# A change to a kernel

A Trainium2 kernel in Tile. Each change is traced through the code before it is run; then its result is given, and at the end why.

## The inputs

From the reference program:

~~~python
D_MODEL = 1024
BATCH = 1
SEQ = 1024
DEPTH = 1
DEC_BATCH = 8
DEC_SEQ = 1
PAST_LEN = 8192
PAGE_SIZE = 128
N_META = 16
D_MIX = D_MODEL
HG_WIDTH = D_MIX // 2
HG_HEAD_DIM = 128
HG_HEADS = HG_WIDTH // HG_HEAD_DIM
HG_CHUNK = 64
SSM_WIDTH = D_MIX - HG_WIDTH
SSM_HEAD_DIM = 64
SSM_HEADS = SSM_WIDTH // SSM_HEAD_DIM
SSM_GROUPS = 2
SSM_STATE = 128
SSM_CHUNK = 128
CONV_WIDTH = 4
CONV_DIM = SSM_WIDTH + 2 * SSM_GROUPS * SSM_STATE
D_FF = 2816
D_IN_PROJ = 4 * HG_WIDTH + SSM_WIDTH + CONV_DIM + SSM_HEADS
SPLITS = (HG_WIDTH, 2 * HG_WIDTH, 3 * HG_WIDTH, 4 * HG_WIDTH,
          4 * HG_WIDTH + SSM_WIDTH, 4 * HG_WIDTH + SSM_WIDTH + CONV_DIM)
EPS = 1e-6
kernel_name = 'hymba_hgrn2_mamba2_macaron_step'
_drawn_inputs = setup_inputs
def setup_inputs(seed: int = 0) -> dict:
    key = jax.random.key(seed)
    ks = jax.random.split(key, 32)
    f32 = jnp.float32
    def nrm(k, shape, scale):
        return scale * jax.random.normal(k, shape, f32)
    L = DEPTH
    dt0 = jnp.exp(jax.random.uniform(ks[20], (L, SSM_HEADS), f32, math.log(1e-3), math.log(1e-1)))
    return {
        'x_prompt': nrm(ks[0], (BATCH, SEQ, D_MODEL), 1.0),
        'x_sample': nrm(ks[1], (DEC_BATCH, DEC_SEQ, D_MODEL), 1.0),
        'state_hgrn': nrm(ks[2], (L, DEC_BATCH, HG_HEADS, HG_HEAD_DIM, HG_HEAD_DIM), 0.3),
        'state_ssm': nrm(ks[3], (L, DEC_BATCH, SSM_HEADS, SSM_HEAD_DIM, SSM_STATE), 0.1),
        'state_conv': nrm(ks[4], (L, DEC_BATCH, CONV_WIDTH - 1, CONV_DIM), 1.0),
        'meta_tokens': nrm(ks[5], (N_META, D_MODEL), 1.0),
        'lb_logits': nrm(ks[6], (L + 1, HG_WIDTH), 0.5),
        'norm_ffn1': 1.0 + nrm(ks[7], (L, D_MODEL), 0.02),
        'w_ffn1_gate': nrm(ks[8], (L, D_MODEL, D_FF), D_MODEL ** -0.5),
        'w_ffn1_up': nrm(ks[9], (L, D_MODEL, D_FF), D_MODEL ** -0.5),
        'w_ffn1_down': nrm(ks[10], (L, D_FF, D_MODEL), D_FF ** -0.5),
        'norm_mix': 1.0 + nrm(ks[11], (L, D_MODEL), 0.02),
        'w_in': nrm(ks[12], (L, D_MODEL, D_IN_PROJ), D_MODEL ** -0.5),
        'hg_norm': 1.0 + nrm(ks[13], (L, HG_WIDTH), 0.02),
        'conv_w': nrm(ks[14], (L, CONV_WIDTH, CONV_DIM), CONV_WIDTH ** -0.5),
        'conv_b': nrm(ks[15], (L, CONV_DIM), 0.01),
        'dt_bias': dt0 + jnp.log(-jnp.expm1(-dt0)),
        'a_log': jnp.log(jax.random.uniform(ks[21], (L, SSM_HEADS), f32, 1.0, 16.0)),
        'd_skip': 1.0 + nrm(ks[16], (L, SSM_HEADS), 0.1),
        'ssm_norm': 1.0 + nrm(ks[17], (L, SSM_WIDTH), 0.02),
        'w_out': nrm(ks[18], (L, D_MIX, D_MODEL), D_MIX ** -0.5),
        'norm_ffn2': 1.0 + nrm(ks[19], (L, D_MODEL), 0.02),
        'w_ffn2_gate': nrm(ks[22], (L, D_MODEL, D_FF), D_MODEL ** -0.5),
        'w_ffn2_up': nrm(ks[23], (L, D_MODEL, D_FF), D_MODEL ** -0.5),
        'w_ffn2_down': nrm(ks[24], (L, D_FF, D_MODEL), D_FF ** -0.5),
        'norm_final': 1.0 + nrm(ks[25], (D_MODEL,), 0.02),
    }
def setup_inputs(seed=0):
    import zlib
    import numpy as np
    out = dict(_drawn_inputs(seed))
    spreads = {}
    factors = {'norm_ffn1': 4.262,
     'hg_norm': 8.0,
     'conv_b': 4.043,
     'ssm_norm': 5.452,
     'norm_ffn2': 8.0,
     'norm_final': 2.804}
    for name, (base, spread) in spreads.items():
        noise = np.random.default_rng([zlib.crc32(name.encode()), seed]).standard_normal(out[name].shape)
        drawn = base * np.exp(spread * noise) if base else spread * noise
        out[name] = __import__('jax').numpy.asarray(drawn.astype(out[name].dtype))
    for name, factor in factors.items():
        out[name] = (out[name] * factor).astype(out[name].dtype)
    return out
~~~

## The kernel

This version passes the check below. Parts that the changes do not touch are left out, as marked.

~~~python
import math
from contextlib import ExitStack
import concourse.bass as bass
import concourse.tile as tile
from concourse import mybir
from concourse.masks import make_identity
from concourse._compat import with_exitstack
F32 = mybir.dt.float32
F32R = mybir.dt.float32r
U8 = mybir.dt.uint8
AF = mybir.ActivationFunctionType
ALU = mybir.AluOpType
PSUM = bass.MemoryType.PSUM
DRAM = bass.MemoryType.DRAM
P = 128
D = 1024
KT = D // P
NM = 16
SEQ = 1024
TP = NM + SEQ
NS = 8
T = TP + NS
DFF = 2816
EPS = 1e-6
Q = T // 4
CHUNKS = [(0, 350), (350, 350), (700, 348)]
TO = T - NM
CHUNKS_O = [(NM, 344), (NM + 344, 344), (NM + 688, 344)]
CW = 350
SW = 1056
NH = 4
SLOTS = {"u": 30, "s": 8}
NC = 9
CT = [(128 * c, 128) for c in range(8)] + [(1024, 16)]
LEVELS = [1, 2, 4, 8, 16, 32, 64]
C_Q, C_F, C_I, C_G, C_Z, C_X, C_DT = 0, 512, 1024, 1536, 2048, 2560, 3584
class Pack:
    def __init__(self, K, tag="s"):
        self.K = K
        self.tag = tag
        self.left = 0
# ... lines 42 to 55 left out
class Core:
    def __init__(self, ctx, tc):
# ... lines 58 to 60 left out
        self.const = ent(tc.tile_pool(name="const", bufs=1))
        self.wsp = ent(tc.tile_pool(name="wsp", bufs=6))
        self.tmp = ent(tc.tile_pool(name="tmp", bufs=2))
        self.sml = ent(tc.tile_pool(name="sml", bufs=2))
        self.mis = ent(tc.tile_pool(name="mis", bufs=4, space=PSUM))
        self.dram = ent(tc.tile_pool(name="dr", bufs=1, space=DRAM))
# ... lines 67 to 72 left out
        self.T, self.Q = n, n // 4
# ... lines 74 to 80 left out
    def slot(self, tag, w=SW, dt=F32):
        t = self.big.tile([P, SW], dt, tag=tag, name=self.uid(tag), bufs=SLOTS[tag])
        return t[:, :w]
    def t(self, w=CW):
        t = self.tmp.tile([P, 2 * Q], F32, tag="t", name=self.uid("t"), bufs=9)
        return t[:, :w]
    def raw(self, w=512):
        t = self.tmp.tile([P, 512], F32, tag="r", name=self.uid("r"), bufs=8)
        return t[:, :w]
# ... lines 90 to 92 left out
    def psum(self):
        assert not self.pairs
        return self.acc.tile([P, 512], F32, tag="acc", name=self.uid("acc"))
    def psm(self):
        return self.mis.tile([P, 512], F32, tag="mis", name=self.uid("mis"))
    def pack(self, tag="s"):
        return Pack(self, tag)
    def ws(self, dt=F32R):
        return self.wsp.tile([P, 1024], dt, tag="ws", name=self.uid("ws"))
    def weights(self, ap):
        n, c = 512 // ap.shape[-1], ap.shape[-1]
        out = []
        for part in [ap[:, b] for b in range(ap.shape[1])] if len(ap.shape) == 4 else [ap[:, k : k + n] for k in range(0, ap.shape[1], n)]:
            raw = self.raw()
            self.nc.sync.dma_start(raw.rearrange("p (k c) -> p k c", k=n), part)
            out.append(self.split_w(raw))
        return [[t[:, 512 * i + k * c : 512 * i + k * c + c] for t in out for k in range(n)] for i in range(2)]
    def split_w(self, raw, t=None):
# ... lines 111 to 114 left out
    def split(self, src, hi, lo):
        self.nc.scalar.copy(hi, src)
        self.nc.vector.tensor_sub(lo, src, hi.bitcast(F32))
    def mm3(self, ps, whi, wlo, xhi, xlo, first, last, more=False):
        mm = self.nc.tensor.matmul
        mm(ps, whi, xhi, start=first, stop=False, skip_group_check=more)
        mm(ps, whi, xlo, start=False, stop=False, skip_group_check=more)
        mm(ps, wlo, xhi, start=False, stop=last, skip_group_check=more)
    def rstd(self, out, ps, w, after=None):
# ... lines 124 to 131 left out
        nc.scalar.activation(q, ps, AF.Ln, bias=self.eps)
        nc.scalar.activation(r, q, AF.Exp, scale=-0.5, bias=self.lna)
# ... lines 134 to 153 left out
    def __init__(self, K, h, spread=None):
        self.K, self.h, self.spread = K, h, spread
        self.rt = {}
        self.sq = {}
        self.newton = {}
# ... lines 159 to 162 left out
    def add(self, k, q):
        K = self.K
        hs = self.h[k][:, q * self.K.Q : q * self.K.Q + self.K.Q]
        if q not in self.sq:
            self.sq[q] = K.t(self.K.Q)
            self.an = K.nc.scalar.activation(self.sq[q], hs, AF.Square)
        else:
            t = K.t(self.K.Q)
            self.an = K.nc.scalar.activation(t, hs, AF.Square)
            K.nc.gpsimd.tensor_add(self.sq[q], self.sq[q], t)
    def begin(self, q, table=True):
        K = self.K
        if not self.spread and q // 2 not in self.rt:
            self.rt[q // 2] = K.t(2 * self.K.Q)
        ps = K.psm()
        K.nc.tensor.matmul(ps[:, :self.K.Q], K.ones[D], self.sq[q], start=True, stop=True)
        self.newton[q] = K.rstd(self.r(q), ps[:, :self.K.Q], self.K.Q, self.an if table else None)
# ... lines 180 to 185 left out
        K = self.K
        nc = K.nc
        ps = [K.psm()[:, :self.K.Q] for i in range(2)]
# ... lines 189 to 192 left out
        nc.scalar.activation(r, l, AF.Exp, scale=-0.5, bias=K.lna)
# ... lines 194 to 202 left out
    def __init__(self, K):
        self.K = K
        self.t = None
    def tile(self):
        if self.t is None:
            self.t = self.K.slot("u", self.K.T)
        return self.t
# ... lines 210 to 214 left out
    K.xhi, K.xlo = ([K.slot("u", T, F32R) for k in range(KT)] for i in range(2))
def plain_x(K, norm, wcol, q):
    cs = slice(q * K.Q, q * K.Q + K.Q)
# ... lines 218 to 227 left out
class Blocks:
    def __init__(self, K, half):
        self.K, self.half = K, half
        self.b, self.op = {}, {}
# ... lines 232 to 255 left out
def proj(K, wh, wl, evac, chunks=CHUNKS):
    for c0, w in chunks:
        ps = K.psum()[:, :w]
        for k in range(KT):
            K.mm3(ps, wh[k], wl[k], K.xhi[k][:, c0 : c0 + w], K.xlo[k][:, c0 : c0 + w], k == 0, k == KT - 1)
        evac(c0, w, ps)
def proj_first(K, units):
# ... lines 263 to 268 stand in the diff
        self.at = {}
    def before(self, i, fn):
        self.at.setdefault(max(i, 0), []).append(fn)
    def add(self, mm, post=None):
        self.steps.append((mm, post))
    def run(self):
        for i, (mm, post) in enumerate(self.steps):
            for fn in self.at.pop(i, ()):
                fn()
            mm()
            if post:
                post()
        for i in sorted(self.at):
            for fn in self.at[i]:
                fn()
class Left:
    def __init__(self, K, srcs, n):
        self.K, self.n = K, n
        self.srcs = dict(zip((1, 7, 4, 2), srcs))
        self.raw, self.w = {}, {}
    def load(self, p):
        self.raw[p] = self.K.raw(self.n * P)
        self.K.nc.sync.dma_start(self.raw[p].rearrange("p (k c) -> p k c", k=self.n), self.srcs[p])
# ... lines 292 to 302 left out
    def split(self, p):
        self.hi(p)
        self.lo(p)
    def plan(self, S, s0, late, sums):
        for ps, ds, fn in (
            ((1, 7, 4, 2), (-11, -11, -10, -10), self.load),
            ((5, 6, 7, 3), [d + sums for d in (-7, -7, -6, -5)], self.sum_),
            (ORDER, [2 * i - 4 + late for i in range(7)], self.hi),
            (ORDER, [2 * i - 3 + late for i in range(7)], self.lo),
        ):
            for p, d in zip(ps, ds):
                S.before(s0 + d, lambda p=p, fn=fn: fn(p))
def product(K, ps, w, op, n, first, last, more=False):
    for k in range(n):
        ks = slice(k * K.Q, k * K.Q + K.Q)
        wh, wl = (w[:, o + k * P : o + k * P + P] for o in (0, 512))
        K.mm3(ps, wh, wl, op[0][:, ks], op[1][:, ks], first and k == 0, last and k == n - 1, more)
class Unit:
    def __init__(self, K, w, ops, n, post):
        self.K, self.w, self.ops, self.n, self.post = K, w, ops, n, post
        self.ps = {}
    def bank(self, p, cs, mis):
        b = {2: 1, 3: 5, 4: 7}.get(p, p)
        if (b, cs) not in self.ps:
# ... lines 327 to 332 left out
    def step(self, S, p, c, cs, mis=False):
# ... lines 334 to 344 left out
def pair(K, S, wg, wu, f, ops, spread, hid, late_r, first=None):
# ... lines 346 to 350 left out
    left = Left(K, [wg[:, 0:4, fs], wu[:, 0:4, fs], wu[:, 4:8, fs], wg[:, 4:8, fs]], 4)
# ... lines 352 to 355 left out
    def times_r(n, i, cs, src=None):
# ... lines 357 to 359 left out
    def post(p, cs, b):
# ... lines 361 to 364 left out
        elif p == 2 and (f == 0 or wait and f == 1):
# ... lines 366 to 374 left out
            nc.vector.tensor_add(temp("g1", cs), b, temp("v", cs))
# ... lines 376 to 398 left out
        Unit(K, left.w, [o.op for o in ops], 4, post).both(S)
# ... lines 400 to 408 left out
    order = first(S, left)
# ... lines 410 to 414 left out
    cs = slice(0, 2)
# ... lines 416 to 421 left out
    def __init__(self, K):
        self.K = K
        self.d = {p: K.dram.tile([P, 2, FP, self.K.Q], F32, name=K.uid("hd")) for p in ORDER}
    def jobs(self, S, i, hid, e0, e1):
        K = self.K
# ... lines 427 to 447 left out
        K = self.K
        op = [{}, {}]
        def load(g, c):
            i, n = GROUPS[g]
            op[c][g] = K.slot("u", n * self.K.Q, F32R), K.slot("u", n * self.K.Q, F32R)
            K.nc.sync.dma_start(op[c][g][1].bitcast(F32), self.d[p][:, c, i : i + n].rearrange("p n t -> p (n t)"))
# ... lines 454 to 470 left out
        for _ in range(2):
# ... lines 472 to 475 left out
        def load():
            box.append(K.slot("u", K.T))
            nc.sync.dma_start(box[0], src(o))
# ... lines 479 to 482 left out
    def pieces(p, j, g, b, tag, late=0):
        i0, n = GROUPS[g]
        raw = {}
        def load(a):
            i, o = {11: (0, 0), 12: (1, 0), 21: (0, 1), 22: (1, 1)}[a]
            raw[a] = K.raw(n * P)
            nc.sync.dma_start(raw[a].rearrange("p (k c) -> p k c", k=n), wdv[:, 2 * i0 + i : 2 * (i0 + n) : 2, (2 * j + o) * P : (2 * j + o) * P + P])
# ... lines 490 to 568 left out
    with K.tc.manual_schedule(engines={E.PE, E.DVE, E.Activation, E.SP}):
# ... lines 570 to 586 left out
    K.ident = cst.tile([P, P], F32, name="ident")
    make_identity(nc, K.ident)
    K.ones = {}
    for n in (1, D):
        K.ones[n] = cst.tile([P, P], F32, name=f"ones{n}")
        nc.vector.memset(K.ones[n], 1.0 / n)
    K.eps = cst.tile([P, 1], F32, name="eps")
    nc.vector.memset(K.eps, EPS)
    K.lna = cst.tile([P, 1], F32, name="lna")
    nc.vector.memset(K.lna, -math.log(2.0) / 3.0)
def parameters(K, a):
    nc = K.nc
    rows = {"norm_mix": 8, "norm_ffn2": 8, "conv_w": 32, "conv_b": 8, "hg_norm": 4, "ssm_norm": 4, "lb_logits": 8}
# ... lines 600 to 607 left out
    first = K.const.tile([P, 8], F32, name="col1")
    K.col = K.const.tile([P, n - 8], F32, name="col")
    K.pc = {name: K.col[:, o - 8 : o - 8 + r] for name, (o, r) in off.items()}
    K.pc["norm_ffn1"] = first
    def columns(dst, src):
        m = src.shape[0]
        ps = K.psm()
        nc.tensor.transpose(ps[:, :m], src, K.ident[:m, :m])
        nc.vector.tensor_copy(dst, ps[:, :m])
    return lambda: columns(first, prm[:8, P : 2 * P]), lambda: columns(K.col, prm[: n - 8, :P])
# ... lines 618 to 624 stand in the diff
    for r in range(0, P, 32):
        nc.gpsimd.tensor_copy(K.mid[r : r + 32], K.ident[r : r + 32, r : r + 32])
    K.mask = {}
    for m in LEVELS[:5]:
        nb = 64 // m
# ... lines 630 to 632 left out
        nc.gpsimd.affine_select(fv, on, pattern=[[-2 * m, nb], [0, m]], compare_op=ALU.is_ge, fill=0.0, base=0, channel_multiplier=1)
        nc.gpsimd.affine_select(fv, fv, pattern=[[2 * m, nb], [0, m]], compare_op=ALU.is_ge, fill=0.0, base=m - 1, channel_multiplier=-1)
        u = cst.tile([P, 16], U8, name=f"mask{m}")
        for r in range(0, P, 32):
# ... lines 637 to 643 stand in the diff
    nc.scalar.activation(e[:, 0:8], e[:, 0:8], AF.Exp)
    nc.vector.tensor_add(e[:, 8:12], e[:, 0:4], e[:, 4:8])
    nc.vector.reciprocal(e[:, 8:12], e[:, 8:12])
    K.lb = cst.tile([P, 4], F32, name="lb")
    K.oml = cst.tile([P, 4], F32, name="oml")
    nc.vector.tensor_mul(K.lb, e[:, 0:4], e[:, 8:12])
    nc.vector.tensor_scalar(K.oml, K.lb, -1.0, 1.0, ALU.mult, ALU.add)
    K.dtb = K.st.tile([P, 8])
    nc.sync.dma_start(K.dtb, a["dt_bias"].to_broadcast([P, 8]))
    K.an = K.st.tile([P, 8])
# ... lines 654 to 656 left out
    K.dcol = K.st.tile([P, 4])
    for hf in range(2):
        nc.sync.dma_start(K.dcol[64 * hf : 64 * hf + 64, :], a["d_skip"].rearrange("l (j f) -> f l j", f=2)[hf].to_broadcast([64, 4]))
    K.sel16 = cst.tile([16, 8], F32, name="sel16")
# ... lines 661 to 668 left out
class Input:
    def __init__(self, K, a, wcol, ops, spread):
        self.K, self.wcol, self.ops, self.spread = K, wcol, ops, spread
        self.a = a
        self.raw = {}
        self.x = {}
        self.tiles = [(2 * Q * c + t0, min(P, 2 * Q - t0)) for c in range(2) for t0 in range(0, 2 * Q, P)]
        self.st = K.sml.tile([P, 3, 10], F32, tag="st0", name="st0", bufs=1)
        K.nc.vector.memset(self.st, 1.0)
        self.d = K.dram.tile([D, T], F32, name="xT")
    def load(self, *tiles):
        a = self.a
        parts = [(0, NM, a["meta_tokens"]), (NM, TP, a["x_prompt"][0]), (TP, T, a["x_sample"].rearrange("b s d -> (b s) d"))]
        for i in tiles:
            t0, n = self.tiles[i]
            self.x[i] = self.K.slot("s" if n == P else "u", w=D)[:n]
            for p0, p1, src in parts:
                r0, r1 = max(t0, p0), min(t0 + n, p1)
                if r0 < r1:
                    self.K.nc.sync.dma_start(self.x[i][r0 - t0 : r1 - t0], src[r0 - p0 : r1 - p0])
    def place(self, i):
        K = self.K
        t0, n = self.tiles[i]
        m = 4 if n == P else 8
        ps = {}
# ... lines 694 to 707 left out
        def raw(b):
            for q, cs, src in parts(b):
                K.nc.scalar.copy(self.raw_block(b, q)[:, :, cs], src)
        return scaled, raw
    def place_k(self, k):
        K = self.K
        ps = K.psm()
        for i in range(4):
            K.nc.tensor.transpose(ps[:, i * P : i * P + P], self.x[5 + i][:, k * P : k * P + P], K.ident)
        for q, c0, c1 in ((2, 0, Q), (3, Q, 4 * P)):
# ... lines 718 to 731 left out
        self.K.nc.scalar.activation(self.x[i], self.x[i], AF.Square, accum_out=self.st[:n, 0, i : i + 1])
# ... lines 733 to 738 left out
        K = self.K
        token_rstd(K, *(self.st[:, j] for j in range(3)))
        self.diag = K.slot("u", T)
        for i, (t0, n) in enumerate(self.tiles):
            K.nc.scalar.activation(self.diag[:, t0 : t0 + n], K.ident[:, :n], AF.Identity, scale=self.st[:, 1, i : i + 1])
    def spread_r(self, q):
        K = self.K
        ps = K.psm()[:, :Q]
# ... lines 747 to 754 left out
def token_newton(K, v, r, q):
# ... lines 756 to 759 left out
    nc.vector.tensor_scalar(q, q, -0.5, 1.5, ALU.mult, ALU.add)
    nc.vector.tensor_mul(r, r, q)
def ssm_project(K, a, o):
# ... lines 763 to 769 stand in the diff
    nc.vector.tensor_sub(wd[:, :, 8:16], rw, wd[:, :, 0:8].bitcast(F32))
    dtT = K.slot("u", w=T)[:16]
    def proj_dt(c):
        c0, w = CHUNKS[c]
        ps = K.psum()
# ... lines 775 to 777 left out
        nc.scalar.copy(dtT[:, c0 : c0 + w], ps[:16, :w])
    sc = K.slot("u", w=D)[:24]
    nc.sync.dma_start(sc, a["state_conv"].rearrange("l b j c -> (l b j) c"))
# ... lines 781 to 787 stand in the diff
        rt = K.slot("u", w=T + 3)
        nc.gpsimd.memset(rt[:, 0:3], 0.0)
        left = [3]
        def ev(c0, w, ps):
            nc.scalar.copy(rt[:, 3 + c0 : 3 + c0 + w], ps)
            left[0] -= 1
            if left[0] == 0:
                conv(k, rt)
# ... lines 796 to 814 left out
    proj_first(K, [unit(k) for k in range(3)])
# ... lines 816 to 820 left out
def ssm_decay(K, dtT):
    nc = K.nc
    ps = K.psm()
# ... lines 824 to 832 stand in the diff
    bc = K.dtb[:, None, :].broadcast_to([P, 8, 8])
# ... lines 834 to 853 left out
    K.da = da
# ... lines 855 to 859 left out
    K.cum = small("cum")
# ... lines 861 to 865 left out
    K.wdec = small("wdec")
    nc.vector.tensor_sub(K.wdec[:, 0:72], last[:, 0:72], K.cum[:, 0:72])
    nc.vector.tensor_scalar_min(K.wdec[:, 0:72], K.wdec[:, 0:72], 0.0)
    nc.scalar.activation(K.wdec[:, 0:72], K.wdec[:, 0:72], AF.Exp)
    nc.vector.tensor_mul(K.wdec[:, 0:72], K.wdec[:, 0:72], K.dt[:, 0:72])
    K.ecl = small("ecl")
# ... lines 872 to 889 stand in the diff
        tk = K.pack()
        ec, bt, cbm = tk.tile([P, 4, P]), tk.tile([P, 256]), tk.tile([P, 2, P])
        cs = slice(t0, t0 + n)
# ... lines 893 to 896 left out
        for j in range(4):
            nc.tensor.transpose(px[:n, j * P : (j + 1) * P], xs[j][:, cs], K.ident)
        xx = K.slot("s", w=1024)
        xdt = xx[:, 0:512]
# ... lines 901 to 934 stand in the diff
        hn = hbuf[c % 2]
        if c == 0:
            nc.scalar.copy(hn, ps)
# ... lines 938 to 944 stand in the diff
    so = K.slot("s", w=512)
# ... lines 946 to 952 stand in the diff
    expd = ex.tile([8, 4, P])
# ... lines 954 to 965 stand in the diff
    pev = pe[:, 0:64].rearrange("p (j s b) -> p j s b", j=4, s=2)
    dec = st.tile([P, 4, 8])
    dx = st.tile([P, 4, 8])
# ... lines 969 to 981 left out
    state = {}
    def update(b):
        sb = K.raw().rearrange("p (j n) -> p j n", j=4)
        rw = K.raw()
# ... lines 986 to 997 stand in the diff
        junk = K.t(4 * P).rearrange("p (j n) -> p j n", j=4)
        for j in range(4):
            nc.vector.tensor_tensor_reduce(junk[:, j], sb[:, j], rows[:, 2 + j // 2], 1.0, 0.0, ALU.mult, ALU.add, ys[:, j, b : b + 1])
# ... lines 1001 to 1006 left out
    def skip():
        for j in range(4):
            nc.vector.scalar_tensor_tensor(xs[j][:, TP:T], xs[j][:, TP:T], K.dcol[:, j : j + 1], ys[:, j], ALU.mult, ALU.add)
    return [lambda b=b: sample(b) for b in range(NS + 1)] + [skip]
# ... lines 1011 to 1033 stand in the diff
        nc.tensor.matmul(ps, K.ones[1], v[:, cs], start=True, stop=True)
        an = nc.scalar.activation(v[:, cs], ps, AF.Identity, scale=1.0 / 256, bias=K.eps)
# ... lines 1036 to 1089 stand in the diff
        return K.sml.tile([r, w], F32, tag=tag, name=K.uid(tag), bufs=1)
    vt = K.slot("s", w=1024)
    vt8 = small("vt8", 16, P)
    vs8 = small("vs8", 8, P)
    for half in range(2):
        ps = K.psm()
        for i in range(4):
            t0 = 512 * half + P * i
            nc.tensor.transpose(ps[:, i * P : (i + 1) * P], v[:, t0 : t0 + P], K.ident)
        nc.scalar.copy(vt[:, 512 * half : 512 * half + 512], ps)
    ps = K.psm()
# ... lines 1101 to 1103 left out
    nc.scalar.copy(vs8, ps[:8, P : 2 * P])
    vd = K.dram.tile([8, P], F32, name=K.uid("vd"))
    nc.sync.dma_start(vd, vs8)
# ... lines 1107 to 1112 stand in the diff
    p8 = small("p8", 16, 16)
    nc.gpsimd.memset(p8, 0.0)
    qf = K.slot("s", w=TP)
    nc.vector.tensor_mul(qf, q[:, :TP], f[:, :TP])
    pv = pp.rearrange("p (c t) -> p c t", c=8)
    pd = K.t(256).rearrange("p (c t) -> p c t", c=8)
    nc.gpsimd.memset(pd, 0.0)
    s8 = K.psm()
    ps = K.psm()
    for c in range(8):
# ... lines 1123 to 1131 stand in the diff
        w = TP if m < 16 else 1024
        ps = K.psm()
# ... lines 1134 to 1142 left out
        else:
            nb = 16 // m
            for c in range(8):
# ... lines 1146 to 1160 stand in the diff
        kw = kg[:, :w].rearrange("p (b s i) -> p b s i", s=2, i=m)
        nc.vector.tensor_mul(qw[:, :, 1], qw[:, :, 1], fv[:, :, 0:1].broadcast_to([P, n, m]))
        nc.vector.tensor_mul(kw[:, :, 0], kw[:, :, 0], fv[:, :, 1:2].broadcast_to([P, n, m]))
        fn = fp.tile([P, n])
        nc.vector.tensor_mul(fn, fv[:, :, 0], fv[:, :, 1])
# ... lines 1166 to 1171 stand in the diff
        ps = K.psm()
        for i in range(4):
            t0 = 512 * half + P * i
            nc.tensor.transpose(ps[:, i * P : (i + 1) * P], kg[:, t0 : t0 + P], K.ident)
        nc.scalar.copy(kt[:, 512 * half : 512 * half + 512], ps)
# ... lines 1177 to 1182 stand in the diff
        pu = K.psm()
        cc = range(4 * part, min(4 * part + 4, NC))
# ... lines 1185 to 1188 left out
        for c in cc:
# ... lines 1190 to 1192 left out
                nc.vector.tensor_copy(dst, pu[:, 0:P])
            else:
# ... lines 1195 to 1200 stand in the diff
        for i in range(4):
            c = 4 * half + i
# ... lines 1203 to 1206 left out
        c0 = NM if half == 0 else 0
        pieces.append((po[:, c0:], 512 * half + c0 - NM, 512 - c0))
# ... lines 1209 to 1236 stand in the diff
        nc.tensor.matmul(pr[:, :w], K.ones[1], v[:, cs], start=True, stop=True)
        an = nc.scalar.activation(v[:, cs], pr[:, :w], AF.Identity, scale=1.0 / P, bias=K.eps)
    rstd_wide(K, v, r, an)
    nc.vector.tensor_mul(g, g, r)
def out_proj(K, a, h, part, ops, half, after=None):
    wv = a["w_out"][0].rearrange("(b s k p) c -> s p b k c", p=P, s=2, b=2)[part]
    for u in range(4):
        wh, wl = K.weights(wv[:, :, :, u * 256 : (u + 1) * 256])
# ... lines 1245 to 1258 left out
class Final:
    def __init__(self, K, o, h, nf, i):
        self.K, self.o, self.h, self.nf, self.i = K, o, h, nf, i
        self.t0, self.n = P * i, min(P, self.K.T - P * i)
    def begin(self):
        K, n = self.K, self.n
        self.st = K.sml.tile([P, 4], F32, tag="ssq", name=K.uid("ssq"))
        self.yt = K.slot("u", D)
        self.ps = []
# ... lines 1268 to 1273 left out
    def root(self):
        n, st = self.n, self.st
        self.K.nc.vector.tensor_add(st[:n, 0:1], st[:n, 0:1], st[:n, 1:2])
        token_sqrt(self.K, st[:n, 0:1], st[:n, 2:3])
    def end(self):
        n, st, nf = self.n, self.st, self.nf[0]
        token_newton(self.K, st[:n, 0:1], st[:n, 2:3], st[:n, 3:4])
        for b in range(2):
            qs = slice(512 * b, 512 * b + 512)
# ... lines 1283 to 1285 left out
    def __init__(self, K, o, h, nf, tiles):
        self.K, self.o, self.h, self.nf, self.tiles = K, o, h, nf, tiles
# ... lines 1288 to 1292 left out
        K = self.K
        self.st = K.sml.tile([P, 6, 3], F32, tag="ssl", name="ssl", bufs=1)
# ... lines 1295 to 1302 left out
        K, st = self.K, self.st
        self.ps = [K.psum(), K.psum(), K.psm()]
# ... lines 1305 to 1312 left out
        K, st = self.K, self.st
# ... lines 1314 to 1324 left out
def body(ctx, tc, a, o):
    nc = tc.nc
    K = Core(ctx, tc)
# ... lines 1328 to 1335 left out
        for fn in fns:
# ... lines 1337 to 1400 left out
    def after1(S, h, e3, e0, e1):
# ... lines 1402 to 1404 left out
        jobs = []
# ... lines 1406 to 1409 left out
        def spill(half):
            cs = slice(half * 2 * Q, half * 2 * Q + 2 * Q)
            for k in range(KT):
                nc.sync.dma_start(hsp[k * P : (k + 1) * P, cs], h[k][:, cs])
# ... lines 1414 to 1433 left out
    def spill(i, t):
        nc.sync.dma_start(md[i * P : (i + 1) * P, :], t)
    def split_spilled(i):
        hi, lo = K.slot("u", TO, F32R), K.slot("u", TO, F32R)
        nc.sync.dma_start(lo.bitcast(F32), md[i * P : (i + 1) * P, :])
        nc.scalar.copy(hi, lo.bitcast(F32))
# ... lines 1440 to 1466 stand in the diff
    for k in range(KT):
        t = K.slot("s", TO)
        nc.sync.dma_start(t, hsp[k * P : (k + 1) * P, NM:])
# ... lines 1470 to 1478 left out
    hd2 = [K.dram.tile([P, TO], F32, name=K.uid("hd")) for k in range(KT)]
# ... lines 1480 to 1591 left out
~~~

## The check

Each version is built for the chip and then run in the instruction-level simulator with its race detector on. The run must end, and the outputs must be finite and agree with the reference within bounds. A version can fail by a data race, a semaphore race, a deadlock, NaN or inf, wrong values, a read of memory that it has not written, or a refusal by the build. The simulator fills memory that was never written with NaN and refuses most reads of bytes that still belong to an earlier tile. Tile gives a tile its slot at its first write; tiles of one tag take their slots in the order in which the code first writes them, while other ready work may be reordered; a deadlock over slots is found when the kernel is built. The race detector takes semaphore waits and drains, with what follows from them, as order. Queue order serves between TensorE's matmuls and transposes, except in the row-tile case below; on another engine it does not order a compute instruction's write after an earlier compute instruction's read, whatever the distance. It also counts as data races, when nothing orders them, two engines on one PSUM bank and 32-partition quadrant, reads included; two matmuls from different row tiles of one tiling mode into one bank and quadrant; and two Pool instructions in which different Q7 cores both read or both write the same 16 partitions, the cores being counted from each operand's start partition. A wait on an engine's compute instruction covers its earlier compute instructions. Most reads of SBUF or PSUM bytes last written under another tensor's name are refused, padding included.

## Change 1, to the kernel above

~~~diff
--- before.py
+++ after.py
@@ -263,6 +263,40 @@
     for c in CHUNKS:
         for wh, wl, evac in units:
             proj(K, wh, wl, evac, (c,))
+class Fill:
+    def __init__(self, K, units):
+        self.K = K
+        self.units = units
+        self.done = set()
+        self.jobs, self.period, self.n = [], 1, 0
+        self.steps = self.run()
+    def run(self):
+        K = self.K
+        def load(i):
+            return [K.weights(w) for w in self.units[i][1]] if i < len(self.units) else None
+        ahead = load(0)
+        for i, (name, _, begin, seq) in enumerate(self.units):
+            weights = ahead
+            evs = begin()
+            ahead = load(i + 1)
+            for u, (c0, w) in seq:
+                wh, wl = weights[u]
+                ps = K.psum()[:, :w]
+                for k in range(KT):
+                    K.mm3(ps, wh[k], wl[k], K.xhi[k][:, c0 : c0 + w], K.xlo[k][:, c0 : c0 + w], k == 0, k == KT - 1)
+                    if k == KT - 1:
+                        evs[u](c0, w, ps)
+                    yield
+            self.done.add(name)
+    def __call__(self, n):
+        for _ in range(n):
+            next(self.steps, None)
+            self.n += 1
+            if self.jobs and self.n % self.period == 0:
+                self.jobs.pop(0)()
+    def until(self, name):
+        while name not in self.done:
+            self(1)
 class Steps:
     def __init__(self):
         self.steps = []
@@ -618,7 +652,7 @@
 def constants_mix(K, a):
     nc = K.nc
     cst = K.const
-    K.st = K.pack()
+    K.st, K.st0 = K.pack(), K.pack("u")
     K.tri = cst.tile([P, P], F32, name="tri")
     nc.gpsimd.affine_select(K.tri, K.ones[1], pattern=[[1, P]], compare_op=ALU.is_ge, fill=0.0, base=0, channel_multiplier=-1)
     K.mid = cst.tile([P, 32], U8, name="mid")
@@ -637,7 +671,7 @@
             nc.gpsimd.tensor_copy(u[r : r + 32], f[r : r + 32, r // 2 : r // 2 + 16])
         K.mask[m] = u
     l0, l1 = K.pc["lb_logits"][:, 0:4], K.pc["lb_logits"][:, 4:8]
-    e = K.st.tile([P, 12])
+    e = K.st0.tile([P, 12])
     nc.vector.tensor_max(e[:, 8:12], l0, l1)
     nc.vector.tensor_sub(e[:, 0:4], l0, e[:, 8:12])
     nc.vector.tensor_sub(e[:, 4:8], l1, e[:, 8:12])
@@ -763,7 +797,7 @@
     nc = K.nc
     wv = a["w_in"][0].rearrange("(k p) c -> p k c", p=P)
     pc = K.pc
-    rw = K.st.tile([P, KT, 8])
+    rw = K.st0.tile([P, KT, 8])
     nc.sync.dma_start(rw, wv[:, :, C_DT : C_DT + 8])
     wd = K.sml.tile([P, KT, 16], F32R, tag="wdt", name="wdt", bufs=1)
     nc.scalar.copy(wd[:, :, 0:8], rw)
@@ -781,7 +815,7 @@
     ps = K.psm()
     for k in range(8):
         nc.tensor.transpose(ps[:, 24 * k : 24 * k + 24], sc[:, k * P : (k + 1) * P], K.ident[:24, :24])
-    sb = K.st.tile([P, 8, 8, 3])
+    sb = K.st0.tile([P, 8, 8, 3])
     nc.vector.tensor_copy(sb.rearrange("p k b j -> p (k b j)"), ps[:, :192])
     K.xs = []
     def unit(k):
@@ -824,9 +858,8 @@
     for c, (t0, n) in enumerate(CT):
         nc.tensor.matmul(ps[:n, 8 * c : 8 * c + 8], dtT[:, t0 : t0 + n], K.sel16, start=True, stop=True)
     nc.tensor.matmul(ps[:8, 72:80], dtT[:, TP:T], K.sel16, start=True, stop=True)
-    st = K.st
     def small(name):
-        return st.tile([P, 80])
+        return (K.st if name in ("dt", "dta", "cum", "wdec", "ecl") else K.st0).tile([P, 80])
     K.dt = small("dt")
     x = small("dtx")
     nc.gpsimd.memset(x, 0.0)
@@ -872,18 +905,18 @@
     nc.scalar.activation(K.ecl[:, 0:72], last[:, 0:72], AF.Exp)
     pt = K.psm()
     nc.tensor.transpose(pt[:72, :P], K.cum[:, 0:72], K.ident)
-    ct = st.tile([72, P])
+    ct = K.st0.tile([72, P])
     nc.vector.tensor_copy(ct, pt[:72, :P])
     K.cumd = K.dram.tile([72, P], F32, name="cumd")
     nc.sync.dma_start(K.cumd, ct)
-def ssm_scan(K, a, o):
+def ssm_scan(K, a, o, fill):
     nc = K.nc
-    st = K.st
     hts = K.pack()
     hbuf = [hts.tile([P, 512]) for _ in range(2)]
     xs, B, C = K.xs[0:4], K.xs[4:6], K.xs[6:8]
-    hT = None
-    for c, (t0, n) in enumerate(CT):
+    state = {}
+    def front(c):
+        t0, n = CT[c]
         r8 = slice(8 * c, 8 * c + 8)
         mt = K.slot("s", w=1024).rearrange("p (h t) -> p h t", h=8)
         nc.sync.dma_start(mt[:, :, :n], K.cumd[r8, :n].partition_broadcast(P))
@@ -901,34 +934,37 @@
         xw = xx[:, 512:1024]
         pxv = px[:n].rearrange("p (h d) -> p h d", h=8)
         nc.vector.tensor_mul(xdt[:n].rearrange("p (h d) -> p h d", h=8), pxv, K.dt[:n, r8][:, :, None].broadcast_to([n, 8, 64]))
-        nc.vector.tensor_mul(xw[:n].rearrange("p (h d) -> p h d", h=8), pxv, K.wdec[:n, r8][:, :, None].broadcast_to([n, 8, 64]))
         pb = K.psm()
         for g in range(2):
             nc.tensor.transpose(pb[:n, g * P : (g + 1) * P], B[g][:, cs], K.ident)
         for g in range(2):
             nc.tensor.matmul(pb[:n, 256 + g * P : 256 + g * P + n], B[g][:, cs], C[g][:, cs], start=True, stop=True)
+        nc.vector.tensor_mul(cbm[:n, :, :n], pb[:n, 256:512].rearrange("p (g t) -> p g t", g=2)[:, :, :n], K.tri[:n, None, :n].broadcast_to([n, 2, n]))
         nc.scalar.copy(bt[:n], pb[:n, 0:256])
-        nc.vector.tensor_mul(cbm[:n, :, :n], pb[:n, 256:512].rearrange("p (g t) -> p g t", g=2)[:, :, :n], K.tri[:n, None, :n].broadcast_to([n, 2, n]))
         for hh in range(8):
             nc.scalar.activation(mt[:n, hh, :n], mt[:n, hh, :n], AF.Relu, scale=-1.0, bias=K.cum[:n, 8 * c + hh : 8 * c + hh + 1])
         nc.scalar.activation(mt[:n, :, :n], mt[:n, :, :n], AF.Exp, scale=-1.0)
         for g in range(2):
             nc.vector.tensor_mul(mt[:n, 4 * g : 4 * g + 4, :n], mt[:n, 4 * g : 4 * g + 4, :n], cbm[:n, g, None, :n].broadcast_to([n, 4, n]))
+        nc.vector.tensor_mul(xw[:n].rearrange("p (h d) -> p h d", h=8), pxv, K.wdec[:n, r8][:, :, None].broadcast_to([n, 8, 64]))
+        if c > 0:
+            nc.scalar.activation(ec[:, :, :n], ec[:, :, :n], AF.Exp)
+        state[c] = mt, ec, bt, xdt, xw
+    def back(c, hT):
+        t0, n = CT[c]
+        r8 = slice(8 * c, 8 * c + 8)
+        cs = slice(t0, t0 + n)
+        mt, ec, bt, xdt, xw = state.pop(c)
+        if c > 0:
+            pi = K.psm()
+            for j in range(4):
+                nc.tensor.matmul(pi[:, j * P : j * P + n], hT[:, j * P : (j + 1) * P], C[j // 2][:, cs], start=True, stop=True)
+            nc.vector.tensor_mul(ec[:, :, :n], pi.rearrange("p (j t) -> p j t", j=4)[:, :, :n], ec[:, :, :n])
         py = K.psm()
         for hh in range(8):
             j, f = divmod(hh, 2)
             nc.tensor.matmul(py[64 * f : 64 * f + 64, j * P : j * P + n], xdt[:n, 64 * hh : 64 * hh + 64], mt[:n, hh, :n], start=True, stop=True)
         pyv = py.rearrange("p (j t) -> p j t", j=4)
-        if c > 0:
-            nc.scalar.activation(ec[:, :, :n], ec[:, :, :n], AF.Exp)
-            pi = K.psm()
-            for j in range(4):
-                nc.tensor.matmul(pi[:, j * P : j * P + n], hT[:, j * P : (j + 1) * P], C[j // 2][:, cs], start=True, stop=True)
-            nc.vector.tensor_mul(ec[:, :, :n], pi.rearrange("p (j t) -> p j t", j=4)[:, :, :n], ec[:, :, :n])
-            nc.vector.tensor_add(ec[:, :, :n], pyv[:, :, :n], ec[:, :, :n])
-        for j in range(4):
-            yj = ec[:, j, :n] if c > 0 else pyv[:, j, :n]
-            nc.vector.scalar_tensor_tensor(xs[j][:, cs], xs[j][:, cs], K.dcol[:, j : j + 1], yj, ALU.mult, ALU.add)
         ps = K.psm()
         for g in range(2):
             nc.tensor.matmul(ps[:, 256 * g : 256 * g + 256], bt[:n, g * P : (g + 1) * P], xw[:n, 256 * g : 256 * g + 256], start=True, stop=True)
@@ -938,7 +974,20 @@
         else:
             nc.vector.tensor_mul(hn.rearrange("p (h d) -> p h d", h=8), hT.rearrange("p (h d) -> p h d", h=8), K.ecl[:, r8][:, :, None].broadcast_to([P, 8, 64]))
             nc.vector.tensor_add(hn, hn, ps)
-        hT = hn
+            nc.vector.tensor_add(ec[:, :, :n], pyv[:, :, :n], ec[:, :, :n])
+        for j in range(4):
+            yj = ec[:, j, :n] if c > 0 else pyv[:, j, :n]
+            nc.vector.scalar_tensor_tensor(xs[j][:, cs], xs[j][:, cs], K.dcol[:, j : j + 1], yj, ALU.mult, ALU.add)
+        return hn
+    fill(12)
+    front(0)
+    fill(10)
+    hT = None
+    for c in range(NC):
+        if c + 1 < NC:
+            front(c + 1)
+        hT = back(c, hT)
+        fill(10)
     pf = K.psm()
     for j in range(4):
         nc.tensor.transpose(pf[:, j * P : (j + 1) * P], hT[:, j * P : (j + 1) * P], K.ident)
@@ -946,7 +995,7 @@
     nc.scalar.copy(so, pf)
     nc.sync.dma_start(o["ssm_prompt"][0, 0].rearrange("(j f) p n -> (f p) j n", f=2), so.rearrange("q (j n) -> q j n", j=4))
     K.y = xs
-def ssm_samples(K, a, o):
+def ssm_samples(K, a, o, fill):
     nc = K.nc
     xs, B, C = K.xs[0:4], K.xs[4:6], K.xs[6:8]
     ex = K.pack()
@@ -954,12 +1003,13 @@
     o8 = ex.tile([8, 512])
     nc.gpsimd.memset(o8, 1.0)
     nc.gpsimd.affine_select(expd.rearrange("h j (f p) -> h j f p", f=2), o8.rearrange("h (j f p) -> h j f p", j=4, f=2), pattern=[[-2, 4], [-1, 2], [0, 64]], compare_op=ALU.is_equal, fill=0.0, base=0, channel_multiplier=1)
-    st = K.pack()
+    st = K.st
     pd = K.psm()
     nc.tensor.transpose(pd[:8, 0:8], K.dt[:8, 72:80], K.ident[:8, :8])
     nc.tensor.transpose(pd[:8, 8:16], K.da[:8, 72:80], K.ident[:8, :8])
     dT = st.tile([8, 16])
     nc.vector.tensor_copy(dT, pd[:8, 0:16])
+    fill(2)
     pe = K.psm()
     for j in range(4):
         nc.tensor.matmul(pe[:, 16 * j : 16 * j + 16], expd[:, j], dT, start=True, stop=True)
@@ -986,12 +1036,10 @@
         rows = rw.rearrange("p (i n) -> p i n", i=4)
         nc.sync.dma_start(sb, sv[0, b])
         nc.sync.dma_start(rw, bd[b : b + 1, :].to_broadcast([P, 512]))
-        nc.gpsimd.tensor_mul(sb, sb, dec[:, :, b : b + 1].broadcast_to([P, 4, P]))
-        for g in range(2):
-            j2 = slice(2 * g, 2 * g + 2)
-            up = K.t(2 * P).rearrange("p (j n) -> p j n", j=2)
-            nc.gpsimd.tensor_mul(up, rows[:, g, None].broadcast_to([P, 2, P]), dx[:, j2, b : b + 1].broadcast_to([P, 2, P]))
-            nc.gpsimd.tensor_add(sb[:, j2], sb[:, j2], up)
+        for j in range(4):
+            up = K.t(P)
+            nc.scalar.activation(up, rows[:, j // 2], AF.Identity, scale=dx[:, j, b : b + 1])
+            nc.vector.scalar_tensor_tensor(sb[:, j], sb[:, j], dec[:, j, b : b + 1], up, ALU.mult, ALU.add)
         state[b] = sb, rows
     def output(b):
         sb, rows = state.pop(b)
@@ -1011,23 +1059,23 @@
 def ssm_gate(K, a, g):
     nc = K.nc
     wv = a["w_in"][0].rearrange("(k p) c -> p k c", p=P)
-    units = []
-    for i in (2 * g, 2 * g + 1):
-        def ev(c0, w, ps, y=K.y[i]):
-            t = K.t(w)
-            nc.scalar.activation(t, ps, AF.Silu)
-            nc.vector.tensor_mul(y[:, c0 : c0 + w], y[:, c0 : c0 + w], t)
-        units.append((*K.weights(wv[:, :, C_Z + i * P : C_Z + (i + 1) * P]), ev))
-    for c in CHUNKS_O:
-        for un in units:
-            proj(K, *un, (c,))
-def ssm_norm(K, g, tag):
+    def begin():
+        def evac(y):
+            def ev(c0, w, ps):
+                t = K.t(w)
+                nc.scalar.activation(t, ps, AF.Silu)
+                nc.vector.tensor_mul(y[:, c0 : c0 + w], y[:, c0 : c0 + w], t)
+            return ev
+        return [evac(K.y[2 * g + i]) for i in range(2)]
+    return f"z{g}", [wv[:, :, C_Z + i * P : C_Z + (i + 1) * P] for i in (2 * g, 2 * g + 1)], begin, [(i, c) for c in CHUNKS_O for i in range(2)]
+def ssm_norm(K, g, tag, fill):
     nc = K.nc
     ya, yb = (K.y[2 * g + i][:, NM:] for i in range(2))
     v, r = K.slot(tag, w=TO), K.slot(tag, w=TO)
     nc.scalar.activation(v, ya, AF.Square)
     nc.scalar.activation(r, yb, AF.Square)
-    nc.gpsimd.tensor_add(v, v, r)
+    nc.vector.tensor_add(v, v, r)
+    fill(10)
     for c0, w in CHUNKS_O:
         cs = slice(c0 - NM, c0 - NM + w)
         ps = K.psm()[:, :w]
@@ -1036,54 +1084,37 @@
     rstd_wide(K, v, r, an)
     for i, y in enumerate((ya, yb)):
         nc.vector.scalar_tensor_tensor(y, y, K.pc["ssm_norm"][:, 2 * g + i : 2 * g + i + 1], r, ALU.mult, ALU.mult)
-def hgrn_project(K, a, hd, which, jobs=3):
+def hgrn_unit(K, a, hd, x, u, later=None):
     nc = K.nc
     wv = a["w_in"][0].rearrange("(k p) c -> p k c", p=P)
-    cols = {"q": C_Q, "f": C_F, "v": C_I, "g": C_G}
+    col = {"q": C_Q, "f": C_F, "v": C_I, "g": C_G}[x] + hd * P
     lb, oml = K.lb[:, hd : hd + 1], K.oml[:, hd : hd + 1]
-    out = {}
-    def ev_q(c0, w, ps):
-        nc.scalar.activation(out["q"][:, c0 : c0 + w], ps, AF.Silu)
-    def ev_f(c0, w, ps):
-        f, k = out["f"][:, c0 : c0 + w], out["k"][:, c0 : c0 + w]
-        nc.scalar.activation(k, ps, AF.Sigmoid, scale=-1.0)
-        nc.scalar.activation(f, ps, AF.Sigmoid)
+    first = NM if x == "g" else 0
+    def ev_q(cs, src):
+        nc.scalar.activation(u[x][:, cs], src, AF.Silu)
+    def ev_f(cs, src):
+        f, k = u["f"][:, cs], u["k"][:, cs]
+        nc.scalar.activation(k, src, AF.Sigmoid, scale=-1.0)
+        nc.scalar.activation(f, src, AF.Sigmoid)
         nc.vector.tensor_scalar(f, f, oml, lb, ALU.mult, ALU.add)
         nc.vector.tensor_scalar(k, k, oml, None, ALU.mult)
-    def ev_v(c0, w, ps):
-        nc.scalar.copy(out["v"][:, c0 : c0 + w], ps)
-    def ev_g(c0, w, ps):
-        nc.scalar.activation(out["g"][:, c0 - NM : c0 - NM + w], ps, AF.Silu)
-    def ev_raw(x):
-        left = [3]
-        def ev(c0, w, ps):
-            nc.scalar.copy(out[x][:, c0 : c0 + w], ps)
-            left[0] -= 1
-            if left[0] == 0:
-                c0 = NM if x == "q" else 0
-                (ev_q if x == "q" else ev_f)(c0, T - c0, out[x][:, c0:])
-        return ev
-    evs = {"q": ev_q, "f": ev_f, "v": ev_v, "g": ev_g}
-    if hd == 0:
-        evs.update(q=ev_raw("q"), f=ev_raw("f"))
-    ahead = []
-    def load(x):
-        ahead.append(K.weights(wv[:, :, cols[x] + hd * P : cols[x] + hd * P + P]))
-    load(which[0])
-    for i, x in enumerate(which):
-        out[x] = K.slot("u", w=TO if x == "g" else T)
+    def ev_v(cs, src):
+        nc.scalar.copy(u[x][:, cs], src)
+    act = {"q": ev_q, "f": ev_f, "v": ev_v, "g": ev_q}[x]
+    def ev(c0, w, ps):
+        (ev_v if later is not None else act)(slice(c0 - first, c0 - first + w), ps)
+    def begin():
+        u[x] = K.slot("u", w=T - first)
         if x == "q":
-            nc.gpsimd.memset(out[x][:, :NM], 0.0)
+            nc.gpsimd.memset(u[x][:, :NM], 0.0)
         if x == "f":
-            out["k"] = K.slot("u", w=T)
-        if i + 1 < len(which):
-            load(which[i + 1])
-        proj(K, *ahead[i], evs[x], CHUNKS_O if x in "qg" else CHUNKS)
-        for _ in range(jobs):
-            if K.jobs:
-                K.jobs.pop(0)()
-    return out
-def hgrn_scan(K, a, o, hd, u):
+            u["k"] = K.slot("u", w=T)
+        if later is not None:
+            cs = slice(NM if x == "q" else 0, T - first)
+            later.append(lambda: act(cs, u[x][:, cs]))
+        return [ev]
+    return f"{x}{hd}", [wv[:, :, col : col + P]], begin, [(0, c) for c in (CHUNKS_O if x in "qg" else CHUNKS)]
+def hgrn_scan(K, a, o, hd, u, fill):
     nc = K.nc
     q, f, kg, v = u["q"], u["f"], u["k"], u["v"]
     def small(tag, r, w=P):
@@ -1107,6 +1138,19 @@
     qs = small("qs", P, 24)
     for i, src in enumerate((q, f, kg)):
         nc.scalar.copy(qs[:, 8 * i : 8 * i + 8], src[:, TP:T])
+    states = {}
+    def samples(b0):
+        sb = K.raw().rearrange("p (b v) -> p b v", b=4)
+        vb = K.raw().rearrange("p (b v) -> p b v", b=4)
+        nc.sync.dma_start(sb, a["state_hgrn"][0, b0 : b0 + 4, hd].rearrange("b k v -> k b v"))
+        nc.sync.dma_start(vb, vd[b0 : b0 + 4].partition_broadcast(P))
+        for i in range(4):
+            b = b0 + i
+            nc.scalar.activation(vb[:, i], vb[:, i], AF.Identity, scale=qs[:, 16 + b : 17 + b])
+            nc.vector.scalar_tensor_tensor(sb[:, i], sb[:, i], qs[:, 8 + b : 9 + b], vb[:, i], ALU.mult, ALU.add)
+        nc.sync.dma_start(o["hgrn_sample"][0, b0 : b0 + 4, hd].rearrange("b k v -> k b v"), sb)
+        states[b0] = sb
+    fill(3)
     fp = K.pack()
     pp = K.slot("s", w=1024)
     nc.gpsimd.memset(pp, 0.0)
@@ -1123,9 +1167,11 @@
         for r in range(0, P, 32):
             cs = slice(P * c + r, P * c + r + 32)
             nc.tensor.matmul(ps[r : r + 32, 32 * c : 32 * c + 32], kg[:, cs], q[:, cs], start=True, stop=True)
-    nc.vector.copy_predicated(pd, K.mid[:, None, :].broadcast_to([P, 8, 32]), ps[:, :256].rearrange("p (c t) -> p c t", c=8))
     nc.tensor.matmul(s8[:16, 64:80], kg[:, 1024:TP], q[:, 1024:TP], start=True, stop=True)
-    nc.vector.copy_predicated(p8, K.mid[:16, :16], s8[:16, 64:80])
+    def diagonal(ps=ps):
+        nc.vector.copy_predicated(pd, K.mid[:, None, :].broadcast_to([P, 8, 32]), ps[:, :256].rearrange("p (c t) -> p c t", c=8))
+        nc.vector.copy_predicated(p8, K.mid[:16, :16], s8[:16, 64:80])
+    copies = [diagonal]
     fe = f
     for li, m in enumerate(LEVELS):
         nb = 64 // m
@@ -1146,15 +1192,19 @@
                 for j in range(4):
                     r = slice(32 * j, 32 * j + 32)
                     nc.tensor.matmul(ps[r, 16 * c : 16 * c + 16], kg[:, P * c + 32 * j : P * c + 32 * j + 32], qv[:, c, nb * j : nb * j + nb, 1], start=True, stop=True)
-            pvm = pd.rearrange("p c (b s i) -> p c b s i", s=2, i=m)[:, :, :, 1]
-            nc.vector.copy_predicated(pvm, K.mask[m].rearrange("p (b i) -> p b i", i=m)[:, None].broadcast_to([P, 8, nb, m]), ps[:, :P].rearrange("p (c b i) -> p c b i", c=8, i=m))
-            if m == 16:
-                for r in range(0, P, 32):
-                    nc.scalar.copy(pv[r : r + 32, :, r : r + 32], pd[r : r + 32])
+            def copy(m=m, nb=nb, ps=ps):
+                pvm = pd.rearrange("p c (b s i) -> p c b s i", s=2, i=m)[:, :, :, 1]
+                nc.vector.copy_predicated(pvm, K.mask[m].rearrange("p (b i) -> p b i", i=m)[:, None].broadcast_to([P, 8, nb, m]), ps[:, :P].rearrange("p (c b i) -> p c b i", c=8, i=m))
+                if m == 16:
+                    for r in range(0, P, 32):
+                        nc.scalar.copy(pv[r : r + 32, :, r : r + 32], pd[r : r + 32])
+            copies.append(copy)
         if m < 16:
             q8 = qf[:, 1024:TP].rearrange("p (b s i) -> p b s i", s=2, i=m)
             nc.tensor.matmul(s8[:16, 8 * li : 8 * li + 8], kg[:, 1024:TP], q8[:, :, 1], start=True, stop=True)
-            nc.vector.copy_predicated(p8.rearrange("p (b s i) -> p b s i", s=2, i=m)[:, :, 1], K.mask[m][:16, 0:8].rearrange("p (b i) -> p b i", i=m), s8[:16, 8 * li : 8 * li + 8].rearrange("p (b i) -> p b i", i=m))
+            def copy8(li=li, m=m):
+                nc.vector.copy_predicated(p8.rearrange("p (b s i) -> p b s i", s=2, i=m)[:, :, 1], K.mask[m][:16, 0:8].rearrange("p (b i) -> p b i", i=m), s8[:16, 8 * li : 8 * li + 8].rearrange("p (b i) -> p b i", i=m))
+            copies.append(copy8)
         n = w // (2 * m)
         fv = fe[:, : w // m].rearrange("p (b s) -> p b s", s=2)
         qw = qf[:, :w].rearrange("p (b s i) -> p b s i", s=2, i=m)
@@ -1166,6 +1216,12 @@
         if m == 8:
             f16 = fn
         fe = fn
+        for copy in copies:
+            copy()
+        copies = []
+        if m in (2, 16):
+            samples({2: 0, 16: 4}[m])
+        fill(5)
     kt = K.slot("s", w=1024)
     kt8 = small("kt8", 16, P)
     for half in range(2):
@@ -1177,6 +1233,7 @@
     ps = K.psm()
     nc.tensor.transpose(ps[:16, 0:P], kg[:, 1024:TP], K.ident)
     nc.scalar.copy(kt8, ps[:16, 0:P])
+    fill(4)
     ss = K.slot("s", w=1024).rearrange("p (c v) -> p c v", c=8)
     s9 = small("s9", P, P)
     for part in range(3):
@@ -1195,6 +1252,7 @@
                 fc = fe[:, c : c + 1] if c < 8 else f16[:, 64:65]
                 nc.vector.scalar_tensor_tensor(dst, ss[:, c - 1], fc, pu[:, i * P : (i + 1) * P], ALU.mult, ALU.add)
     nc.sync.dma_start(o["hgrn_prompt"][0, 0, hd], s9)
+    fill(6)
     pieces = []
     for half in range(2):
         po = K.psm()
@@ -1209,28 +1267,18 @@
     po8 = K.psm()
     nc.tensor.matmul(po8[:, 0:16], vt8, p8, start=True, stop=False)
     nc.tensor.matmul(po8[:, 0:16], ss[:, 7], qf[:, 1024:TP], start=False, stop=True)
-    def samples(b0):
-        sb = K.raw().rearrange("p (b v) -> p b v", b=4)
-        vb = K.raw().rearrange("p (b v) -> p b v", b=4)
-        nc.sync.dma_start(sb, a["state_hgrn"][0, b0 : b0 + 4, hd].rearrange("b k v -> k b v"))
-        nc.sync.dma_start(vb, vd[b0 : b0 + 4].partition_broadcast(P))
-        nc.gpsimd.tensor_mul(sb, sb, qs[:, 8 + b0 : 12 + b0, None].broadcast_to([P, 4, P]))
-        nc.gpsimd.tensor_mul(vb, vb, qs[:, 16 + b0 : 20 + b0, None].broadcast_to([P, 4, P]))
-        nc.gpsimd.tensor_add(sb, sb, vb)
-        for i in range(4):
-            b = b0 + i
-            nc.tensor.matmul(po8[:, 16 + b : 17 + b], sb[:, i], qs[:, b : b + 1], start=True, stop=True)
-        nc.sync.dma_start(o["hgrn_sample"][0, b0 : b0 + 4, hd].rearrange("b k v -> k b v"), sb)
-    K.jobs += [lambda: samples(0), lambda: samples(4)]
+    for b in range(NS):
+        nc.tensor.matmul(po8[:, 16 + b : 17 + b], states[b // 4 * 4][:, b % 4], qs[:, b : b + 1], start=True, stop=True)
     pieces.append((po8, 1024 - NM, 24))
     return pieces
-def hgrn_out(K, hd, pieces, g, tag):
+def hgrn_out(K, hd, pieces, g, tag, fill):
     nc = K.nc
     v, r = K.slot(tag, w=TO), K.slot(tag, w=TO)
     for ps, c0, w in pieces:
         cs = slice(c0, c0 + w)
         nc.scalar.activation(v[:, cs], ps[:, :w], AF.Square)
         nc.vector.scalar_tensor_tensor(g[:, cs], ps[:, :w], K.pc["hg_norm"][:, hd : hd + 1], g[:, cs], ALU.mult, ALU.mult)
+    fill(5)
     for ps, c0, w in pieces:
         cs = slice(c0, c0 + w)
         pr = K.psm()
@@ -1440,27 +1488,49 @@
         nc.vector.tensor_sub(lo, lo.bitcast(F32), hi.bitcast(F32))
         return hi, lo
     ssm_project(K, a, o)
-    K.jobs = ssm_samples(K, a, o)
-    ssm_scan(K, a, o)
-    nc.sync.dma_start(o["conv_sample"][0, :, 0:2, :], a["state_conv"][0, :, 1:3, :])
-    kept = []
-    for hd in range(NH):
-        u = hgrn_project(K, a, hd, "qfv", 4 if hd == 0 else 3)
-        pieces = hgrn_scan(K, a, o, hd, u)
-        if hd < 2:
-            ssm_gate(K, a, hd)
-            ssm_norm(K, hd, "s")
-        if hd == 0:
-            for i in range(2):
-                spill(2 + i, K.y[i][:, NM:])
-        if hd == 3:
-            opa = [split_spilled(i) for i in range(4)]
-        u.update(hgrn_project(K, a, hd, "g"))
-        hgrn_out(K, hd, pieces, u["g"], "s" if hd < 3 else "u")
-        if hd < 2:
-            spill(hd, u["g"])
-        else:
-            kept.append(u["g"])
+    later = []
+    us = [{} for _ in range(NH)]
+    order = "q0 f0 v0 g0 q1 f1 v1 g1 z0 q2 f2 v2 g2 q3 f3 v3 z1 g3".split()
+    raw = ("q0", "f0", "g0", "q1")
+    K.y = K.xs[0:4]
+    fill = Fill(K, [ssm_gate(K, a, int(n[1])) if n[0] == "z" else hgrn_unit(K, a, int(n[1]), n[0], us[int(n[1])], later if n in raw else None) for n in order])
+    kept, opa = [], []
+    with K.tc.manual_schedule(engines={mybir.EngineType.PE}):
+        ssm_scan(K, a, o, fill)
+        fill.until("g0")
+        for fn in later:
+            fn()
+        jobs = ssm_samples(K, a, o, fill)
+        nc.sync.dma_start(o["conv_sample"][0, :, 0:2, :], a["state_conv"][0, :, 1:3, :])
+        for hd in range(NH):
+            fill.until(f"v{hd}")
+            fill(4)
+            if hd == 3:
+                fill.jobs, fill.period = [lambda i=i: opa.append(split_spilled(i)) for i in range(3)], 16
+            pieces = hgrn_scan(K, a, o, hd, us[hd], fill)
+            g = us[hd]["g"] if hd < 3 else None
+            if hd == 0:
+                fill.jobs, fill.period = jobs, 4
+            if hd < 3:
+                fill.until(f"g{hd}")
+                hgrn_out(K, hd, pieces, g, "s", fill)
+            if hd == 0:
+                fill.until("z0")
+                fill(10)
+                ssm_norm(K, 0, "s", fill)
+                for i in range(2):
+                    spill(2 + i, K.y[i][:, NM:])
+            if hd < 2:
+                spill(hd, g)
+            elif hd == 2:
+                kept.append(g)
+        fill.until("z1")
+        ssm_norm(K, 1, "s", fill)
+        fill.until("g3")
+    for i in range(len(opa), 4):
+        opa.append(split_spilled(i))
+    hgrn_out(K, 3, pieces, us[3]["g"], "u", lambda n: None)
+    kept.append(us[3]["g"])
     kept += [y[:, NM:] for y in K.y[2:]]
     K.tokens(TO)
     h = []
~~~

### Trace

1. The diff, hunk by hunk.
   - `Fill`: a generator that issues one `mm3` group per step. It touches `raw` (tag r, 8), `ws` (6) and acc PSUM.
   - `K.st0`: a pack of tag u for `e`, `rw`, `sb`, `ct` and the smalls not named in a list. `K.st` keeps five smalls.
   - `ssm_scan`: split into `front(c)`/`back(c)`, with `fill` calls. It touches s slots and mis PSUM.
   - `ssm_samples`: `K.st` replaces a new pack, and Pool work moves to ScalarE/VectorE.
   - `ssm_gate`: becomes a unit descriptor.
   - `ssm_norm`: the Pool add becomes VectorE, plus `fill(10)`.
   - `hgrn_unit`: replaces `hgrn_project`; `later` defers activations on tag u tiles.
   - `hgrn_scan`: `samples` move inside, predicated copies are deferred, fills are added.
   - `hgrn_out`: one fill.
   - Body: unit order, PE manual schedule, `for fn in later`, jobs.

2. `Fill` step count. A unit runs `for u, (c0, w) in seq`, and inside it `for k in range(KT)` with one `yield` per k. `KT = 8`. q, f, v and g units each have three chunks (`CHUNKS` or `CHUNKS_O`), so 24 steps per unit. Steps 1–24 are q0, 25–48 f0, 49–72 v0, 73–96 g0, 97–120 q1. `self.done.add(name)` runs only when the generator resumes after a unit's last yield, so "g0" is marked at step 97, the same call that runs `begin()` for q1.

3. Weight slots. One 128-column unit splits into two raws and two `ws` tiles; a z unit takes four. With `ahead = load(i + 1)`, g1 plus z0 is 2 + 4 = 6, z0 plus q2 is 6, v3 plus z1 is 6. The pool is `bufs=6`, and older weights are released by matmuls already issued on PE. This closes.

4. Is a u slot short in the scan? `xhi` and `xlo` hold 16 and `K.xs` 8, giving 24. q0, f0 with k0, v0 and g0 add 5, q1 adds 1: 30 of `"u": 30`. `st0` must be free by then. Its printed last use is the `K.cumd` DMA from `ct`. `K.da` is read in `ssm_samples`; its allocation is left out, and the name list holds "dta". The printed lines show no excess.

5. s slots in the scan. `K.st` 1, `hts` 1 (2 × 512 of 1056 columns), and per chunk `mt`, `tk` (512 + 256 + 256 = 1024) and `xx`: 3. `front(c + 1)` before `back(c)` keeps two chunks, 6. The total is 8 of `"s": 8`. `front(c + 2)` follows `back(c)`, whose readers end without needing it. This closes at exactly 8.

6. mis PSUM with PE in program order. The order is px, pb for chunk c+1, then pi, py, ps for chunk c. The fifth, `ps`, needs one of the four released, for example px. px is read by the `xdt` and `xw` multiplies of `front(c + 1)`, which depend only on `K.dt`, `K.wdec`, px and an s slot for `xx`. No cycle shows.

7. Who writes what the deferred activations read? In `hgrn_unit`, with `later` given, `ev` calls `ev_v`, a plain `nc.scalar.copy(u[x][:, cs], src)`. `begin` appends `later.append(lambda: act(cs, u[x][:, cs]))` with `cs = slice(NM if x == "q" else 0, T - first)`. So the lambda joins the list when the unit begins, not when it ends. `raw = ("q0", "f0", "g0", "q1")` passes `later` to four units.

8. Where does `Fill` stand when `later` is run? `ssm_scan` calls `fill(12)`, `fill(10)`, then `fill(10)` once per trip of `for c in range(NC)` with `NC = 9`: 12 + 10 + 90 = 112 steps. First trips: the initial 22 steps leave q0 two short of its end, and the fill after c = 0 reaches 32, inside f0. Middle trip, c = 4: 22 + 50 = 72, v0 complete. c = 7: 102, q1 begun at 97. Last trip, c = 8: 112. Left-out lines of `ssm_scan` are unchanged text from a version without a `fill` argument, so none can add a step.

9. Next comes `fill.until("g0")`. `done` already holds "g0" from step 97, so `while name not in self.done` runs zero times. Then `for fn in later: fn()` sees four lambdas: q0, f0, g0 and q1.

10. Test each. q0, f0 and g0 have all three chunks copied by step 96: fully written. For q1, steps 97–104 copy columns 16–359, steps 105–112 copy 360–703. The third chunk, `(NM + 688, 344)`, is columns 704–1047 and is steps 113–120, not yet issued. `begin` memsets only `[:, :NM]`. The q1 lambda issues `nc.scalar.activation(u["q"][:, 16:1048], ..., AF.Silu)` over columns 16–1047.

11. Could Tile order the third copy before that Silu? The Silu is traced before the step-113 matmul, and its in-place access of 704–1047 precedes the copy in program order. Dependency tracking keeps the later copy behind it as a write after an access. It cannot supply the data. So 344 columns of the q1 tile are read while holding either bytes of the slot's former tile or never-written memory.

12. Consequence beyond the read. When step 120 comes (`fill(4)` reaches 116, `fill(3)` 119, the first `fill(5)` passes it), `ev_v` copies the raw projection into 704–1047 and no Silu follows, since `later` is not run again. Head 1 would therefore also have unactivated q in a third of its columns. The unwritten read comes earlier, and the check refuses it.

13. Remaining places, briefly. The `ssm_samples` operations are legal: `AF.Identity` with a `[P,1]` scale, and `scalar_tensor_tensor` with one `[P,1]` scalar from `dec`. `hgrn_scan` moves `fe`-dependent products ahead of the predicated copies; `ps`, `qf` and `p8` are tile-tracked, and the `copy` closures bind `ps`, `m`, `nb`, `li` by default arguments. PSUM readers under Tile are serialised per bank.

14. `samples(0)` and `samples(4)` run at m = 2 and 16, before `po8` reads `states`; both `sb` tiles stay in tag r with room among 8. In `ssm_norm`, `fill(10)` precedes the matmuls and touches other tiles. `K.y = K.xs[0:4]` is set before `ssm_gate`'s `begin` reads it.

15. Weighing. The unfinished q1 tile is certain on every schedule, because it follows from program order and the fixed count of 112 against 120. A slot deadlock at build would come earlier, but the counts of steps 3 to 6 show none. The forecast is a refusal of the Silu's read of columns 704–1047 of q1, as bytes unwritten under that tile.

Verdict before the run: it reads memory that it has not written, or goes out of bounds (chance of passing: 4 in 100).

### Result

The version read memory that it had not written, or went out of bounds.

~~~text
RuntimeError: Attempt to read data for sbuf tensor u_1315_10534 (id: 1089) accessed memory that's potentially conflicting with
  - u_868_6928 (line 82, id: 745)
  - u_1006_7957 (line 82, id: 871)
  - u_1110_8683 (line 82, id: 971)
 [len(self.mem_ids) =
~~~

## Trying a fix

Step 10 found it: the q1 Silu reads columns 704–1047 before steps 113–120 write them. u_1315_10534 is likely q1; u_868_6928, u_1006_7957 and u_1110_8683 are earlier tag-u tiles, created at line 82. The message is cut. The wait must name q1.

~~~diff
--- before.py
+++ after.py
@@ -1498,5 +1498,5 @@
     with K.tc.manual_schedule(engines={mybir.EngineType.PE}):
         ssm_scan(K, a, o, fill)
-        fill.until("g0")
+        fill.until("q1")
         for fn in later:
             fn()
~~~

Waiting for q1 runs steps 113 to 121, so all four deferred tiles are complete. Step 121 begins f1, but its first write comes at step 128, after fill(2), fill(4) and part of fill(3). By then the B and C slots of ssm_samples should be released; q0, f0, k0, v0, g0, q1, f1 and k1 fit in 30 with x and y. The later until calls absorb the shift of nine steps. Left-out lines or a hidden fault remain the risk. Chance of passing: 77 in 100.

The patched version passed the check.

The pass confirms that completing q1 before `later` runs cures the fault (not run on a chip). Nine more steps now precede the `ssm_samples` matmuls on TensorE. "The wait must name q1" is too strong: eight further steps after `fill.until("g0")` would also write the last chunk. The release of the B and C slots was a guess at left-out lines. No other printed place needs the same mending.

## Why change 1 failed

The rule comes from the check: most reads of bytes that still belong to an earlier tile are refused; and Tile orders a read only after writes that stand before it in the program. Before the change, the counter `left` in `ev_raw` ran the activation of q0 and f0 only when the third chunk had been copied, and `ev_q` activated q1 chunk by chunk from PSUM, so the count of steps did not matter.

A chip would be harmed too (not run): by the code, the third chunk's raw copy lands after the only Silu, so a third of q1 stays unactivated.

The trace in hindsight. Steps 7 to 10 decided it, and the pass with only the wait changed bears them out.

Step 12 is false in its count: "`fill(4)` reaches 116, `fill(3)` 119, the first `fill(5)` passes it" omits `fill(2)` in `ssm_samples`. The values are 114, then 118, and `fill(3)` passes 120 to reach 121. Its conclusion stands.

Step 4 rested on left-out lines for the eight `K.xs` slots in tag u. The build got as far as simulation, so no slot deadlock was found, which settles the doubts of steps 3 to 6. The patched version shows no second fault.

To carry over. When projections become a stepwise generator with deferred activations, count the steps issued before the deferred list runs and check that every unit that has appended to the list at its start has also written its last chunk.
